# A change to a kernel

A Trainium2 kernel in raw Bass. Each change is traced through the code before it is run; then its result is given, and at the end why.

## The inputs

From the reference program:

~~~python
D_MODEL = 1024
BATCH = 1
SEQ = 1024
DEPTH = 1
HEAD_DIM = 64
ATTN_WIDTH = 3 * D_MODEL // 4
N_ATTN_HEADS = ATTN_WIDTH // HEAD_DIM
CONV_WIDTH = D_MODEL - ATTN_WIDTH
MIX_WIDTH = ATTN_WIDTH + CONV_WIDTH
IN_WIDTH = 4 * ATTN_WIDTH + 4 * CONV_WIDTH
CONV_K = 3
DILATED_PATTERNS = ((128, 1), (512, 4), (2048, 16))
BLOCK = 128
ROPE_THETA = 10000.0
NORM_EPS = 1e-6
N_MEM = 256
EPS = 1e-6
MLSTM_HEADS = 4
MLSTM_HEAD_DIM = D_MODEL // MLSTM_HEADS
MLSTM_DIM = MLSTM_HEADS * MLSTM_HEAD_DIM
MLSTM_CHUNK = 128
CONV_WIDTH_2 = 4
SGU_GROUPS = 8
SGU_GROUP_DIM = D_MODEL // SGU_GROUPS
SGU_DIM = SGU_GROUPS * SGU_GROUP_DIM
SGU_CHUNK = 128
N_BRANCH = 2
IN_WIDTHS = (2 * MLSTM_DIM, MLSTM_DIM, MLSTM_DIM, MLSTM_HEADS, MLSTM_HEADS, SGU_DIM, SGU_DIM, N_BRANCH * D_MODEL)
IN_DIM = sum(IN_WIDTHS)
SPLIT_POINTS = tuple(int(s) for s in np.cumsum(IN_WIDTHS)[:-1])
XATTN_HEADS = 4
XATTN_HEAD_DIM = D_MODEL // XATTN_HEADS
XATTN_DIM = XATTN_HEADS * XATTN_HEAD_DIM
def setup_inputs(seed=0):
    out = dict(first_inputs(seed))
    for name, value in second_inputs(seed + 1).items():
        if name != "x":
            out[name + "_2"] = value
    return out
def setup_inputs(seed=0):
    import zlib
    import numpy as np
    out = dict(_drawn_inputs(seed))
    spreads = {}
    factors = {'norm_post_g': 4.059,
     'norm_mix_g_2': 3.753,
     'b_gate_2': 8.0,
     'conv_b_2': 49.031,
     'mh_norm_g_2': 6.629,
     'sgu_norm_g_2': 8.0,
     'b_s_2': 5.117,
     'norm_x_g_2': 8.0,
     'norm_mem_g_2': 8.0,
     'norm_moe_g_2': 3.042,
     'b_rg_2': 34.19,
     'b_re_2': 19.67,
     'norm_f_g_2': 7.917}
    for name, (base, spread) in spreads.items():
        noise = np.random.default_rng([zlib.crc32(name.encode()), seed]).standard_normal(out[name].shape)
        drawn = base * np.exp(spread * noise) if base else spread * noise
        out[name] = __import__('jax').numpy.asarray(drawn.astype(out[name].dtype))
    for name, factor in factors.items():
        out[name] = (out[name] * factor).astype(out[name].dtype)
    return out
~~~

## The kernel

This version passes the check below. Parts that the changes do not touch are left out, as marked.

~~~python
from contextlib import ExitStack
import numpy as np
import concourse.bass as bass
from concourse import mybir
F32 = mybir.dt.float32
F32R = mybir.dt.float32r
I32 = mybir.dt.int32
U32 = mybir.dt.uint32
ALU = mybir.AluOpType
ACT = mybir.ActivationFunctionType
AX = mybir.AxisListType.X
P = 128
D = 1024
S = 1024
KC = D // P
NT = S // P
# ... lines 17 to 24 left out
MH, MD, MV = 4, 256, 257
NMEM = 256
NE, NG, EPG, FF = 32, 4, 8, 512
NEXTRA = 2 * S // P
NBLK = NE + NEXTRA
NOWHERE = 8 * S
ALIGN = 32
LINE = 128
# ... lines 33 to 63 left out
        self.sem, self.n = ctx.enter_context(nc.semaphore(name)), 0
# ... lines 65 to 70 left out
        self.nc, self.io, self.ctx, self.in_use = nc, io, ctx, []
        self.small = ctx.enter_context(nc.sbuf_tensor("const_small", [P, CONST_AT["cos"]], F32))
        self.const_in, self.const_rest = (ctx.enter_context(nc.semaphore(n)) for n in ("const_in", "const_rest"))
        self.dve_chain = Tally(nc, ctx, "dve_chain")
        self.act_chain = Tally(nc, ctx, "act_chain")
        self.pool_chain = Tally(nc, ctx, "pool_chain")
    def sem(self, name):
        self.in_use.append(self.nc.alloc_semaphore(name=name))
        return self.in_use[-1]
# ... lines 80 to 84 left out
    def const(self, name):
        return self.small[:, CONST_AT[name]:CONST_AT[name] + CONST_COLS[name]]
    def const_dram(self, name):
        return self.io["consts"][:, CONST_AT[name]:CONST_AT[name] + CONST_COLS[name]]
    def vstep(self, dve, ins):
        dve.wait_ge(self.dve_chain.sem, self.dve_chain.inc(ins))
# ... lines 91 to 95 left out
    def __init__(self, nc, stack, name, shape, side=None):
# ... lines 97 to 99 left out
    def __init__(self, c, stack, tag, sources, groups, R=12, pre=KC, first=None, side=None):
        nc, tag = c.nc, f"{tag}_w"
        self.c, self.tag, self.sources, self.groups, self.R, self.pre = c, tag, sources, groups, R, pre
# ... lines 103 to 135 left out
    def load(self, sp, q0=0, q1=None):
        for q in range(q0, 2 * len(self.sources) if q1 is None else q1):
            pieces, w = self.sources[q // 2]
            if q >= 2:
                sp.wait_ge(self.lo_done, 4 * (q - 1))
            at, k0 = 0, KC // 2 * (q % 2)
            for src in pieces:
                wide = src.shape[-1]
                sp.dma_start(self.half(q, w)[:, :, at:at + wide], src[:, k0:k0 + KC // 2, :]
                             ).then_inc(self.raw_in[q % 2], 16)
                at += wide
# ... lines 147 to 209 left out
        i, kind, a, w, t = weights.groups[g]
# ... lines 211 to 219 left out
def matmul_groups(pe, weights, hT, ps, n_banks, span=None, begun=0):
    for g in span or range(len(weights.groups)):
        i, kind, a, w, t = weights.groups[g]
# ... lines 223 to 270 left out
    weights = Weights(c, stack, "p1", sources, groups, R=11, pre=0)
    weights.at = at
# ... lines 273 to 295 left out
def project_first(c, weights, hT, q_dram, k_dram, v_dram, mixT, heads):
    nc, io = c.nc, c.io
# ... lines 298 to 300 left out
    x_t = io["x"].rearrange("(t p) d -> t p d", p=P)
    NB, SLOTS = 4, 4
    n_xs, n_x, n_sq, n_gain = mixT[:, 0:2, :], mixT[:, 2:2 + SLOTS, :], mixT[:, 6, :], mixT[:, 7, :]
    with ExitStack() as s:
        ss = s.enter_context(nc.sbuf_tensor("n1_ss", [P, 3, NT], F32))
        eps = s.enter_context(nc.sbuf_tensor("n1_eps", [P, 1], F32))
        pn = s.enter_context(nc.psum_tensor("n1_ps", [P, D], F32))
        g_in, x_in = c.sem("n1_g_in"), [c.sem(f"n1_x_in{b}") for b in range(SLOTS)]
        rms_ready, scaled, turned = c.sem("n1_rms"), c.sem("n1_scaled"), c.sem("n1_turned")
        rounded, rest, eps_ready = c.sem("n1_rounded"), c.sem("n1_rest"), c.sem("n1_eps")
# ... lines 311 to 317 left out
        pt = s.enter_context(nc.psum_tensor("p1_pt", [P, 2, BANK], F32))
# ... lines 319 to 326 left out
        NHB = BANK // HD
# ... lines 328 to 529 left out
    nc, io = c.nc, c.io
# ... lines 531 to 755 left out
    return Weights(c, stack, tag, sources, [], R=2 * KC, pre=2 * KC, side="right")
# ... lines 757 to 774 left out
def project_out(c, tag, weights, plain, cols, src, dst, gain, hT_lo=None, post_gain=None, next_weights=None, keep=None,
# ... lines 776 to 778 left out
    with ExitStack() as s:
# ... lines 780 to 786 left out
        ss = s.enter_context(nc.sbuf_tensor(f"{tag}_ss", [P, 6, NT], F32, side="right"))
        eps = s.enter_context(nc.sbuf_tensor(f"{tag}_eps", [P, 1], F32, side="right"))
# ... lines 789 to 794 left out
        pt = s.enter_context(nc.psum_tensor(f"{tag}_pt", [P, D], F32))
        g_in, x_in = c.sem(f"{tag}_g_in"), [c.sem(f"{tag}_x_in{b}") for b in range(2)]
        y_out = [c.sem(f"{tag}_y_out{b}") for b in range(2)]
        post_ready, y_ready, eps_ready = c.sem(f"{tag}_post"), c.sem(f"{tag}_y_ready"), c.sem(f"{tag}_eps_ready")
# ... lines 799 to 803 left out
        rms_ready, scaled, turned = c.sem(f"{tag}_rms"), c.sem(f"{tag}_scaled"), c.sem(f"{tag}_turned")
# ... lines 805 to 816 left out
        with nc.Block() as block:
# ... lines 818 to 945 left out
            def _(dve):
# ... lines 947 to 950 left out
                def scale(t):
# ... lines 952 to 1008 left out
def spatial_gate(c, weights, hT, ps, yb_dram, y_out):
    nc, io = c.nc, c.io
# ... lines 1011 to 1013 left out
    NB = 4
    yb_t = yb_dram.rearrange("(t p) d -> t p d", p=P)
    with ExitStack() as s:
# ... lines 1017 to 1019 left out
        gain = s.enter_context(nc.sbuf_tensor("sgu_gain", [P, D], F32))
        sq = s.enter_context(nc.sbuf_tensor("sgu_sq", [P, D], F32))
        ws = s.enter_context(nc.sbuf_tensor("sgu_ws", [P, 8, P], F32))
        bs = s.enter_context(nc.sbuf_tensor("sgu_bs", [P, 8], F32))
        ss = s.enter_context(nc.sbuf_tensor("sgu_ss", [P, 2 * NT], F32))
        eps = s.enter_context(nc.sbuf_tensor("sgu_eps", [P, 1], F32))
# ... lines 1026 to 1028 left out
        eps_ready, ws_ready, v_ready = c.sem("sgu_eps_ready"), c.sem("sgu_ws_ready"), c.sem("sgu_v_ready")
        rms_ready, gated = c.sem("sgu_rms"), c.sem("sgu_gated")
        gate_ready, mixed, mix_kept = c.sem("sgu_gate_ready"), c.sem("sgu_mixed"), c.sem("sgu_mix_kept")
        with nc.Block() as block:
# ... lines 1033 to 1061 left out
            def _(act):
                act.wait_ge(eps_ready, 1)
                weights.before(act, 0)
                for g in span:
                    i, kind, a, wd, t = groups[g]
# ... lines 1067 to 1082 left out
                    if g == per - 1:
                        nc.scalar.activation(ss[:, NT:], ss[:, 0:NT], ACT.Sqrt, scale=1.0 / D,
                                             bias=eps[:, :]).then_inc(rms_ready, 1)
            @block.vector
            def _(dve):
# ... lines 1088 to 1104 left out
                for g in range(per, 3 * per + 1):
# ... lines 1106 to 1112 left out
                    if g > per:
                        i, kind, a, wd, t = groups[g - 1]
# ... lines 1115 to 1123 left out
def output_gate(c, weights, hT, ps, og_dram, y_out, out):
    nc, io = c.nc, c.io
    groups = weights.groups
    span, halves, chunks = weights.part(*GATE_PANELS)
    NB = 4
    og_t = og_dram.rearrange("(t p) d -> t p d", p=P)
    with ExitStack() as s:
        og = s.enter_context(nc.sbuf_tensor("og", [P, NT, D], F32))
        ga = s.enter_context(nc.sbuf_tensor("og_gate", [P, NB, BANK], F32))
        gbias = s.enter_context(nc.sbuf_tensor("og_bias", [P, D], F32))
        gain = s.enter_context(nc.sbuf_tensor("og_gain", [P, D], F32))
        done, freed = weights.done, weights.freed
        bias_in, gate_ready, gated = c.sem("og_bias_in"), c.sem("og_gate_ready"), c.sem("og_gated")
        with nc.Block() as block:
# ... lines 1138 to 1153 left out
            def _(act):
                gates = 0
                weights.before(act, span.start)
                act.wait_ge(y_out, 16 * NT)
                for g in span:
                    i, kind, a, wd, t = groups[g]
# ... lines 1160 to 1172 left out
            def _(dve):
                dve.wait_ge(bias_in, 32)
                gates = 0
                for g in span:
                    i, kind, a, wd, t = groups[g]
# ... lines 1178 to 1193 left out
class FirstChunk:
    def __init__(self, c, stack):
        self.qk = stack.enter_context(c.nc.sbuf_tensor("ml_qk_first", [P, 2 * KC, P], F32, side="right"))
        self.v = stack.enter_context(c.nc.sbuf_tensor("ml_v_first", [P, MH, MV], F32, side="right"))
        stack.enter_context(c.nc.sbuf_tensor("ml_v_rest", [P, ALIGN - MH * MV % ALIGN - 4], F32, side="right"))
# ... lines 1199 to 1208 left out
class WideRows:
# ... lines 1210 to 1219 left out
    def load(self, engine, t):
        engine.dma_start(self.wide[:, t % 2, :], self.dram[t].rearrange("k h n -> (k h n)").partition_broadcast(P)
                         ).then_inc(self.landed[t % 2], 16)
# ... lines 1223 to 1226 left out
def project_qkv(c, weights, hT, ps, qk_dram, v_dram, wide_rows, chunks, cols, decay, og_out):
    nc, io = c.nc, c.io
# ... lines 1229 to 1231 left out
    NB, NSUB, TAPS = 4, 2 * D // P, 4
# ... lines 1233 to 1236 left out
    with ExitStack() as s:
# ... lines 1238 to 1259 left out
        with nc.Block() as block:
# ... lines 1261 to 1313 left out
            def _(act):
# ... lines 1315 to 1343 left out
                for g in span:
                    i, kind, a, wd, t = groups[g]
# ... lines 1346 to 1375 left out
            def _(dve):
# ... lines 1377 to 1391 left out
                one = c.const("ones")[0:MH, :]
# ... lines 1393 to 1430 left out
def mlstm(c, qk_dram, v_dram, wide_rows, chunks, cols, decay, og_dram, yb_dram, mT, next_weights, out, out_cols):
    nc, io = c.nc, c.io
    og_t, yb_t = og_dram.rearrange("(t p) d -> t p d", p=P), yb_dram.rearrange("(t p) d -> t p d", p=P)
    R = MD ** -0.5
    with ExitStack() as s:
# ... lines 1436 to 1444 left out
        sq = s.enter_context(nc.sbuf_tensor("ml_sq", [P, MD], F32))
        den = s.enter_context(nc.sbuf_tensor("ml_den", [P, 2], F32))
        ss = s.enter_context(nc.sbuf_tensor("ml_ss", [P, 3, MH], F32))
        eps = s.enter_context(nc.sbuf_tensor("ml_eps", [P, 1], F32))
        og = s.enter_context(nc.sbuf_tensor("ml_og", [P, 2, D], F32))
        yb = s.enter_context(nc.sbuf_tensor("ml_yb", [P, D], F32))
# ... lines 1451 to 1464 left out
        rms_ready, m_ready, m_kept = c.sem("ml_rms"), c.sem("ml_m_ready"), c.sem("ml_m_kept")
# ... lines 1466 to 1471 left out
        with nc.Block() as block:
# ... lines 1473 to 1494 left out
            def _(pool):
                ready = 0
# ... lines 1497 to 1499 left out
                pool.dma_start(yb[:, :], yb_t[0]).then_inc(yb_in, 16)
                for t in range(NT):
                    if t + 1 < NT:
# ... lines 1503 to 1507 left out
                        nc.gpsimd.tensor_tensor(m, m, yb[:, :], ALU.add).then_inc(m_ready, 1)
                        pool.wait_ge(m_ready, t + 1)
                        pool.dma_start(yb[:, :], yb_t[t + 1]).then_inc(yb_in, 16)
                    if t + 2 < NT:
                        pool.dma_start(og[:, t % 2, :], og_t[t + 2]).then_inc(og_in[t % 2], 16)
                    upto = next_weights.pre * (t + 1) // NT
                    next_weights.prepare(pool, ready, upto)
                    ready = upto
# ... lines 1516 to 1574 left out
            def _(dve):
# ... lines 1576 to 1618 left out
                def invert_rms(t):
                    dve.wait_ge(rms_ready, t + 1)
                    if t >= 1:
                        dve.wait_ge(rows_scaled, t)
                    nc.vector.reciprocal(ss[:, 2, :], ss[:, 1, :]).then_inc(rstd_ready, 1)
                def mix_last():
# ... lines 1625 to 1632 left out
                    nc.vector.tensor_tensor(hh[:, t % 2, :], hh[:, t % 2, :], yb[:, :], ALU.add).then_inc(m_ready, 1)
# ... lines 1634 to 1666 left out
            def _(act):
                def exps(t):
                    act.wait_ge(e_pre, t + 1)
                    nc.scalar.activation(e[:, :, :], e[:, :, :], ACT.Exp, scale=-1.0).then_inc(e_exp, 1)
                def keys(t):
# ... lines 1672 to 1674 left out
                    for h in range(MH):
                        nc.scalar.activation(kn[:, h * MD:(h + 1) * MD], p_t[:, h * MD:(h + 1) * MD],
                                             ACT.Copy, scale=cols[:, t, C_WS, h:h + 1]).then_inc(kn_ready, 1)
# ... lines 1678 to 1683 left out
                def keep_mixed(t):
                    act.wait_ge(m_turned, t + 1)
                    nc.scalar.activation(mT[:, :, t * P:(t + 1) * P], p_t[:, :].rearrange("p (k n) -> p k n", k=KC),
                                         ACT.Copy).then_inc(m_kept, 1)
                def out_high(t, signal):
                    act.wait_ge(m_kept, t + 1)
                    act.wait_ge(c_done, MH * (NT - 2))
                    nc.scalar.activation(out.m_hi[:, t, :, :], mT[:, :, t * P:(t + 1) * P], ACT.Copy).then_inc(signal, 1)
# ... lines 1692 to 1694 left out
                for t in range(NT):
# ... lines 1696 to 1703 left out
                    for h in range(MH):
                        act.wait_ge(h_ready, MH * t + h + 1)
                        if h == 0 and t >= 1:
                            act.wait_ge(rms_ready, t)
# ... lines 1708 to 1713 left out
                    nc.scalar.activation(ss[:, 1, :], ss[:, 0, :], ACT.Sqrt, scale=1.0 / MD, bias=eps[:, :]
                                         ).then_inc(rms_ready, 1)
# ... lines 1716 to 1730 left out
def memory_projections(c, weights, hT, ps, q_dram, qT, kT, v):
    nc, io = c.nc, c.io
# ... lines 1733 to 1735 left out
    NB, TM = 4, NMEM // P
    with ExitStack() as s:
# ... lines 1738 to 1742 left out
        gain = s.enter_context(nc.sbuf_tensor("nm_g", [P, D], F32))
        ss = s.enter_context(nc.sbuf_tensor("nm_ss", [P, 3, TM], F32))
        eps = s.enter_context(nc.sbuf_tensor("nm_eps", [P, 1], F32))
        pt = s.enter_context(nc.psum_tensor("nm_ps", [P, TM, D], F32))
        done, freed = weights.done, weights.freed
        q_out, q_in = [c.sem(f"xp_q_out{b}") for b in range(NB)], c.sem("xp_q_in")
        x_in, eps_ready, rms_ready, scaled = c.sem("nm_x_in"), c.sem("nm_eps"), c.sem("nm_rms"), c.sem("nm_scaled")
# ... lines 1750 to 1752 left out
        with nc.Block() as block:
# ... lines 1754 to 1757 left out
            def _(sp):
                for t in range(TM):
                    sp.dma_start(x[:, t, :], mem_t[t]).then_inc(x_in, 16)
                sp.dma_start(gain[:, :], io["norm_mem_g_2"].partition_broadcast(P)).then_inc(x_in, 16)
# ... lines 1762 to 1780 left out
            def _(act):
                weights.before(act, 0)
                act.wait_ge(eps_ready, 1)
                act.wait_ge(x_in, 16 * (TM + 1))
                for g, (i, kind, a, wd, t) in enumerate(groups):
                    if g in (0, 2):
                        u = g // 2
                        c.astep(act, nc.scalar.activation(junk[:, :], x[:, u, :], ACT.Square, accum_out=ss[:, 0, u:u + 1]))
                        nc.scalar.activation(ss[:, 1, u:u + 1], ss[:, 0, u:u + 1], ACT.Sqrt, scale=1.0 / D,
                                             bias=eps[:, :]).then_inc(rms_ready, 1)
                    if g in (5, 7):
                        u = (g - 5) // 2
                        act.wait_ge(turned, u + 1)
                        nc.scalar.activation(mnT.hi[:, :, memory_tile(u)], pt[:, u, :].rearrange("p (k n) -> p k n", k=KC),
                                             ACT.Copy).then_inc(rounded, 1)
# ... lines 1796 to 1806 left out
                    nc.scalar.activation(out, ps(g)[:, 0:wd], ACT.Copy).then_inc(freed, 1)
# ... lines 1808 to 1811 left out
            def _(dve):
                nc.vector.memset(eps[:, :], EPS).then_inc(eps_ready, 1)
                weights.take_first_los(dve)
                dve.wait_ge(x_in, 16 * (TM + 1))
                for t in range(TM):
                    dve.wait_ge(rms_ready, t + 1)
# ... lines 1818 to 1824 left out
def memory_attention(c, qT, kT, v, oT, next_weights):
    nc = c.nc
    steps = [(h, half, t) for h in range(4) for half in range(2) for t in range(4)]
    N, R = len(steps), MD ** -0.5
    with ExitStack() as s:
        pr = s.enter_context(nc.sbuf_tensor("xa_p", [P, 3, NMEM], F32))
        pT = s.enter_context(nc.sbuf_tensor("xa_pT", [P, 2, 2, BANK], F32))
        mx = s.enter_context(nc.sbuf_tensor("xa_max", [P, 4, N], F32))
        ps = s.enter_context(nc.psum_tensor("xa_ps", [P, 3, BANK], F32))
        pt = s.enter_context(nc.psum_tensor("xa_pt", [P, 2, BANK], F32))
# ... lines 1835 to 1837 left out
        with nc.Block() as block:
# ... lines 1839 to 1895 left out
            def _(act):
# ... lines 1897 to 1902 left out
                for i in range(N + 4):
                    if i < N:
# ... lines 1905 to 1907 left out
                        nc.scalar.activation(pr[:, i % 3, :], ps[:, i % 3, 0:NMEM], ACT.Exp, bias=mx[:, 1, i:i + 1],
                                             scale=R, accum_out=mx[:, 2, i:i + 1]).then_inc(expd, 1)
# ... lines 1910 to 1921 left out
def load_router(c, sp, wr, bias, w_in):
    io = c.io
    with c.nc.allow_non_contiguous_dma(reason="36 columns, once"):
        sp.dma_start(wr[:, :, 0:NG], by_rows(io["w_rg_2"], 0, NG)).then_inc(w_in, 16)
# ... lines 1926 to 1932 stand in the diff
        def sb(name, shape, dt=F32):
            return s.enter_context(nc.sbuf_tensor(f"rt_{name}", shape, dt))
        lg = sb("logits", [P, NT, NR])
        el, e4, e32 = sb("el", [P, NT, NE]), sb("e4", [P, NT, NG]), sb("e32", [P, NT, NE])
        both, oh = sb("oh12", [P, 2, NT, NE]), sb("oh", [P, NE, NT], F32R)
        earlier, every = sb("earlier", [P, P], F32R), sb("every", [P, P], F32R)
        of_group, seen = sb("of_group", [P, NT, NG]), sb("seen", [P, NE, NT])
        oh1, oh2 = both[:, 0, :, :], both[:, 1, :, :]
        gm, pg = sb("gmax", [P, NT]), sb("pgroup", [P, NT])
        idx, idx12 = sb("idx", [P, NT]), sb("idx12", [P, 2, NT])
        idx1, idx2 = idx12[:, 0, :], idx12[:, 1, :]
        rank, over, move = sb("rank", [P, 2, NT]), sb("over", [P, NE, NT]), sb("move", [P, NE])
        wide = sb("wide", [P, 2, NT, NE])
        v1, v2, r = sb("v1", [P, NT]), sb("v2", [P, NT]), sb("r", [P, NT])
        cnt_i, counts, padded, pend, start = sb("cnt_i", [P, NE], I32), sb("counts", [P, NE, NT]), sb("padded", [P, NE]), sb("pend", [P, NE]), sb("start", [P, NE])
        cmp = sb("cmp", [P, NEXTRA, NE])
        be, nb = sb("be", [P, NEXTRA]), sb("nb", [P, 1])
        dest_f, lo_i, lo, hi = sb("dest_f", [P, 2, NT]), sb("lo_i", [P, 2, NT], I32), sb("lo", [P, 2, NT]), sb("hi", [P, 2, NT])
# ... lines 1951 to 1956 stand in the diff
        pt = s.enter_context(nc.psum_tensor("rt_pt", [P, BANK], F32))
        pre, expd, chosen, cleared = c.sem("rt_pre"), c.sem("rt_expd"), c.sem("rt_chosen"), c.sem("rt_cleared")
        ranked, placed, tabled = c.sem("rt_ranked"), c.sem("rt_placed"), c.sem("rt_tabled")
        iota32 = c.const("iota32").rearrange("p (t e) -> p t e", t=NT)
        iota4 = iota32[:, :, 0:NG]
        def bc(x, n):
            return x.unsqueeze(2).to_broadcast([P, NT, n])
        def route_sp(sp):
            expert_weights.load(sp, 0, up=False)
            expert_weights.load(sp, 1)
        def route_pool(pool):
            nc.gpsimd.tensor_copy(every[:, :], c.const("ones")).then_inc(filled, 1)
            nc.gpsimd.tensor_copy(earlier[:, :], c.const("before")).then_inc(filled, 1)
# ... lines 1970 to 1972 left out
            nc.gpsimd.memset(xg[:, :, :], 0.0).then_inc(cleared, 1)
            pool.wait_ge(cleared, 1)
            pool.wait_ge(slots, 1)
        def route_pe(pe):
# ... lines 1977 to 1987 left out
        def route_act(act):
# ... lines 1989 to 1992 left out
        def route_dve(dve):
            V = nc.vector
            def step(ins):
                c.vstep(dve, ins)
# ... lines 1997 to 2004 left out
            V.tensor_tensor(e4[:, :, :], lg[:, :, 0:NG], bc(gm[:, :], NG), ALU.subtract).then_inc(pre, 1)
# ... lines 2006 to 2018 left out
            dve.wait_ge(expd, 2)
            step(V.tensor_scalar(r[:, :], v2[:, :], 1.0, None, ALU.add))
# ... lines 2021 to 2026 stand in the diff
                                      fresh[:, :, :].rearrange("p e t -> p (e t)"),
                                      pn[:, 0, :, :].rearrange("p e t -> p (e t)"), 0.0, ALU.mult, ALU.add))
            step(V.tensor_scalar(cnt_i[:, :], counts[:, :, NT - 1], float(P - 1), None, ALU.add))
            step(V.tensor_scalar(cnt_i[:, :], cnt_i[:, :], 7, 7, ALU.arith_shift_right, ALU.logical_shift_left))
            step(V.tensor_copy(padded[:, :], cnt_i[:, :]))
            step(V.tensor_scalar(padded[:, :], padded[:, :], -float(P), 0.0, ALU.add, ALU.max))
            step(V.tensor_tensor_scan(pend[:, :], c.const("ones")[:, 0:NE], padded[:, :], 0.0, ALU.mult, ALU.add))
# ... lines 2034 to 2055 left out
                V.scalar_tensor_tensor(d2[:, k, :, 0, :], c.const("tokid").unsqueeze(2).to_broadcast([P, NT, NBLK]),
                                       1.0, d2[:, k, :, k, :].bitcast(F32), ALU.add, ALU.mult)
            for i in range(4):
                k, t = 1 - i // 2, i % 2 * (NT // 2)
                V.tensor_tensor(d1[:, k * NT + t:k * NT + t + NT // 2, :],
                                c.const("iota").unsqueeze(1).to_broadcast([P, NT // 2, P]),
                                lo[:, k, t:t + NT // 2].unsqueeze(2).to_broadcast([P, NT // 2, P]), ALU.is_equal
                                ).then_inc(placed, 1)
            dve.wait_ge(tabled, 1)
            step(V.tensor_scalar(none[:, :], pt[:, 0:NBLK], 0.5, float(NOWHERE), ALU.is_lt, ALU.mult))
            V.scalar_tensor_tensor(slot_token[:, :], pt[:, 0:NBLK], -1.0, none[:, :], ALU.add, ALU.add
# ... lines 2067 to 2079 stand in the diff
                                 bounds_check=S - 1, oob_is_err=False).then_inc(landed, 16)
class ExpertWeights:
    def __init__(self, c, extra_expert):
        self.c, self.extra_expert, KF = c, extra_expert, FF // P
        self.w1s, self.w3s, self.w2s = [None, None], [None, None], [None, None]
# ... lines 2085 to 2088 left out
    def allocate(self, stack, j, up=False, down=False):
        nc = self.c.nc
        if up:
            self.w1s[j] = stack.enter_context(nc.sbuf_tensor(f"ex_w1_{j}", [P, KC * FF], F32))
            self.w3s[j] = stack.enter_context(nc.sbuf_tensor(f"ex_w3_{j}", [P, KC * FF], F32))
        if down:
            self.w2s[j] = stack.enter_context(nc.sbuf_tensor(f"ex_w2_{j}", [P, FF // P * D], F32))
# ... lines 2096 to 2098 left out
    def load(self, sp, b, up_lo=None, down_lo=None, up=True, down=True):
        if b < NE:
            at = slice(b, b + 1)
        else:
            at = bass.ds(sp.value_load(self.extra_expert[0:1, b - NE:b - NE + 1], min_val=0, max_val=NE - 1), 1)
        j = b % 2
        if up:
            if b >= 2:
                sp.wait_ge(up_lo, 4 * (b - 2) + 2)
            sp.dma_start(self.w1s[j][:, :], self.w1[at].rearrange("e p n -> (e p) n")).then_inc(self.w1_in[j], 16)
            if b >= 2:
                sp.wait_ge(up_lo, 4 * (b - 2) + 4)
            sp.dma_start(self.w3s[j][:, :], self.w3[at].rearrange("e p n -> (e p) n")).then_inc(self.w3_in[j], 16)
        if down:
# ... lines 2113 to 2119 stand in the diff
        n = 0
        for b in range(NB):
            for m, half in (("w1", 0), ("w1", 1)):
# ... lines 2123 to 2135 left out
        yield None, "turn_h", NB - 1, 0
        for half in range(2):
# ... lines 2138 to 2146 stand in the diff
        raws = {"w1": weights.w1s, "w3": weights.w3s, "w2": weights.w2s}
        raw_in = {"w1": weights.w1_in, "w3": weights.w3_in, "w2": weights.w2_in}
# ... lines 2149 to 2154 stand in the diff
        p_x = s.enter_context(nc.psum_tensor("ex_px", [P, D], F32))
        p_a = s.enter_context(nc.psum_tensor("ex_pa", [P, FF], F32))
        p_b = s.enter_context(nc.psum_tensor("ex_pb", [P, FF], F32))
        p_h = s.enter_context(nc.psum_tensor("ex_ph", [P, FF], F32))
# ... lines 2159 to 2165 stand in the diff
        y_ready = c.sem("ex_y_ready")
        r_gathers = c.sem("ex_rest_gathers")
        r_free, r_w_in, r_idx, r_x_in, r_x_turned, r_x_kept = (
            c.sem(f"ex_rest_{n}") for n in ("free", "w_in", "idx", "x_in", "x_turned", "x_kept"))
        r_a_done, r_a_ready, r_h_ready, r_h_turned, r_h_kept, r_y_done, r_y_ready, r_y_out = (
            c.sem(f"ex_rest_{n}") for n in ("a_done", "a_ready", "h_ready", "h_turned", "h_kept", "y_done", "y_ready",
                                            "y_out"))
# ... lines 2173 to 2175 left out
        def over_rest(eng, body):
            n = eng.value_load(n_rest[0:1, 0:1], min_val=0, max_val=NEXTRA - 1)
# ... lines 2178 to 2180 left out
                        body(3 * j + u)
        with nc.Block() as block:
# ... lines 2183 to 2188 stand in the diff
                    e = sp.value_load(weights.extra_expert[0:1, bass.ds(i + 1, 1)], min_val=0, max_val=NE - 1)
# ... lines 2190 to 2198 stand in the diff
                sp.wait_ge(all_stored, 1)
                combine_sp(sp)
            @block.gpsimd
            def _(pool):
                route_pool(pool)
                def gather(b):
# ... lines 2205 to 2239 stand in the diff
            @block.tensor
            def _(pe):
                route_pe(pe)
# ... lines 2243 to 2256 left out
                def up(n, b, half, ps, freed):
                    pe.wait_ge(up_lo, 4 * b + (2 if ps is p_b else 0) + half + 1)
# ... lines 2259 to 2274 left out
                def down(n, b, half):
                    pe.wait_ge(down_lo, 2 * b + half + 1)
                    if half == 0:
                        pe.wait_ge(h_lo, b + 1)
                        if b >= 1:
                            pe.wait_ge(y_ready, b)
# ... lines 2281 to 2300 left out
                def block_of_rest(i):
# ... lines 2302 to 2317 left out
                    pe.wait_ge(y_ready, NB)
# ... lines 2319 to 2326 left out
            def _(act):
                route_act(act)
                def round_hi(n):
# ... lines 2330 to 2334 left out
                    nc.scalar.activation(w_hi[:, n % RING, :], raw_half(n), ACT.Copy).then_inc(hi_done, 1)
                def keep_x(b):
                    act.wait_ge(x_turned, b + 1)
                    nc.scalar.activation(xT_hi[:, :], p_x[:, :], ACT.Copy).then_inc(x_hi, 1)
                def keep_h(b):
                    act.wait_ge(h_turned, b + 1)
                    nc.scalar.activation(hT_hi[:, :], p_h[:, :], ACT.Copy).then_inc(h_hi, 1)
# ... lines 2342 to 2345 left out
                    nc.scalar.activation(a[:, :], p_a[:, :], ACT.Silu).then_inc(a_ready, 1)
                def store(b, n):
# ... lines 2348 to 2354 stand in the diff
                keep_x(0)
                for n, m, b, half in steps():
# ... lines 2357 to 2367 left out
                def block_of_rest(i):
                    act.wait_ge(r_a_done, i + 1)
# ... lines 2370 to 2376 stand in the diff
                for j in range(2):
                    act.wait_ge(y_out[j], 16 * ((NB + 1 - j) // 2))
                act.sem_inc(all_stored, 1)
                combine_act(act)
            @block.vector
            def _(dve):
                route_dve(dve)
                def take_lo(n):
                    m, b, half = pieces[n]
                    dve.wait_ge(hi_done, n + 1)
                    nc.vector.tensor_tensor(w_lo[:, n % RING, :], raw_half(n), w_hi[:, n % RING, :].bitcast(F32),
                                            ALU.subtract).then_inc(down_lo if m == "w2" else up_lo, 1)
# ... lines 2389 to 2394 left out
                def gate(b, n):
# ... lines 2396 to 2413 left out
                def block_of_rest(i):
                    dve.wait_ge(r_x_turned, i + 1)
                    nc.vector.tensor_copy(xg[:, 1, :], p_x[:, :]).then_inc(r_x_kept, 1)
                    dve.wait_ge(r_a_ready, i + 1)
                    nc.vector.tensor_tensor(h[:, :], a[:, :], p_b[:, :], ALU.mult).then_inc(r_h_ready, 1)
                    dve.wait_ge(r_h_turned, i + 1)
# ... lines 2420 to 2477 stand in the diff
        self.hi, self.lo = hi, lo
INS = ["x", "norm_pre_g", "w_in", "conv_w", "w_out", "norm_post_g", "mem_2", "norm_mix_g_2", "w_in_2", "b_gate_2",
       "b_if_2", "conv_w_2", "conv_b_2", "mh_norm_g_2", "sgu_norm_g_2", "b_s_2", "w_out_2", "norm_x_g_2",
       "norm_mem_g_2", "w_xq_2", "w_xkv_2", "w_xo_2", "norm_moe_g_2", "w_rg_2", "b_rg_2", "w_re_2", "b_re_2", "w1_2",
       "w3_2", "w2_2", "norm_f_g_2"]
WHOLE = {"norm_pre_g", "w_in", "conv_w", "w_out", "norm_post_g", "norm_f_g_2"}
# ... lines 2484 to 2491 stand in the diff
    qk2, v2 = (nc.dram_tensor(n, shape, F32, kind="Internal").ap()
               for n, shape in (("qk2_columns", (NT, P, 2 * KC, P)), ("v2_rows", (S, D))))
    q3 = nc.dram_tensor("q3_columns", (KC, P, S), F32, kind="Internal").ap()
    with ExitStack() as ctx:
        c = Core(nc, io, ctx)
        def table(name, shape, dt=I32):
            return ctx.enter_context(nc.sbuf_tensor(name, shape, dt))
        gates = table("gates", [P, 2, NT], F32)
        slot_token, slot_row = table("slot_token", [P, NBLK]), table("slot_row", [P, NBLK])
        extra_expert, n_rest = table("extra_expert", [P, NEXTRA]), table("n_rest", [P, 1])
        with ExitStack() as late:
            with ExitStack() as front:
# ... lines 2504 to 2554 left out
                    memory_projections(c, memory, Halves(cols, hT_lo), banks, q3, plain, kT, v)
                weights = out_weights(c, front, "o3", io["w_xo_2"])
# ... lines 2557 to 2563 stand in the diff
                project_out(c, "o3", weights, plain, cols, x2, x3, io["norm_moe_g_2"], keep=xn, router=(wr, bias, logits),
                            early=lambda sp: expert_weights.load(sp, 0, down=False))
# ... lines 2566 to 2574 stand in the diff
    nc = bacc.Bacc("TRN2", target_bir_lowering=False, num_devices=1)
    arrays = {}
    for name in INS:
# ... lines 2578 to 2581 left out
    io = {n: nc.dram_tensor(n, a.shape, mybir.dt.from_np(a.dtype), kind="ExternalInput").ap() for n, a in arrays.items()}
    io["out"] = nc.dram_tensor("out", (S, D), F32, kind="ExternalOutput").ap()
# ... lines 2584 to 2586 left out
~~~

## The check

Each version is built for the chip and then run in the instruction-level simulator with its race detector on. The run must end, and the outputs must be finite and agree with the reference within bounds. A version can fail by a data race, a semaphore race, a deadlock, NaN or inf, wrong values, a read of memory that it has not written, or a refusal by the build. The simulator fills memory that was never written with NaN and refuses most reads of bytes that still belong to an earlier tile.

## Change 1, to the kernel above

~~~diff
--- before.py
+++ after.py
@@ -1926,7 +1926,7 @@
         sp.dma_start(wr[:, :, NG:], by_rows(io["w_re_2"], 0, NE)).then_inc(w_in, 16)
     sp.dma_start(bias[:, 0:NG], io["b_rg_2"].partition_broadcast(P)).then_inc(w_in, 16)
     sp.dma_start(bias[:, NG:], io["b_re_2"].partition_broadcast(P)).then_inc(w_in, 16)
-def route(c, expert_weights, pl, bias, gates, slot_token, slot_row, extra_expert, n_rest, xg):
+def route(c, expert_weights, pl, bias, gates, slot_token, slot_row, slot_sum, extra_expert, n_rest, xg):
     nc = c.nc
     NR = NG + NE
     with ExitStack() as s:
@@ -1951,6 +1951,7 @@
         d1, d2 = sb("d1", [P, 2 * NT, P], F32R), sb("d2", [P, 2, NT, 2, NBLK], F32R)
         fresh = sb("fresh", [P, NE, NT])
         none, row = sb("none", [P, NBLK]), sb("row", [P, NBLK])
+        spare_row, gates_ready = sb("spare_row", [P, 1]), c.sem("rt_gates_ready")
         slots, filled = c.sem("rt_slots"), c.sem("rt_filled")
         pk = s.enter_context(nc.psum_tensor("rt_pk", [P, 2, NE, NT], F32))
         pn = s.enter_context(nc.psum_tensor("rt_pn", [P, 2, NE, NT], F32))
@@ -2021,6 +2022,7 @@
             step(V.reciprocal(r[:, :], r[:, :]))
             step(V.tensor_tensor(gates[:, 0, :], pg[:, :], r[:, :], ALU.mult))
             step(V.tensor_tensor(gates[:, 1, :], gates[:, 0, :], v2[:, :], ALU.mult))
+            V.tensor_scalar(spare_row[:, :], c.const("tokid")[:, 0:1], float(S), None, ALU.add).then_inc(gates_ready, 1)
             dve.wait_ge(filled, 5)
             dve.wait_ge(ranked, 1)
             step(V.tensor_tensor_scan(counts[:, :, :].rearrange("p e t -> p (e t)"),
@@ -2067,13 +2069,15 @@
                                    ).then_inc(slots, 1)
             step(V.scalar_tensor_tensor(row[:, :], pt[:, NBLK:2 * NBLK], float(S), none[:, :], ALU.mult, ALU.add))
             step(V.scalar_tensor_tensor(slot_row[:, :], pt[:, 0:NBLK], -1.0, row[:, :], ALU.add, ALU.add))
+            step(V.scalar_tensor_tensor(row[:, :], pt[:, 0:NBLK], -1.0, none[:, :], ALU.add, ALU.add))
+            step(V.tensor_scalar(slot_sum[:, 0:NBLK], row[:, :], spare_row[:, :], None, ALU.min))
             step(V.tensor_tensor(cmp[:, :, :], pend[:, :].unsqueeze(1).to_broadcast([P, NEXTRA, NE]),
                                  c.const("blk")[:, 0:NEXTRA].unsqueeze(2).to_broadcast([P, NEXTRA, NE]), ALU.is_le))
             step(V.tensor_reduce(be[:, :], cmp[:, :, :], AX, ALU.add))
             step(V.tensor_scalar(extra_expert[:, :], be[:, :], float(NE - 1), None, ALU.min))
             step(V.tensor_scalar(nb[:, :], pend[:, NE - 1:NE], 1.0 / P, -1.0, ALU.mult, ALU.add))
             step(V.tensor_scalar(n_rest[:, :], nb[:, :], 0.0, None, ALU.max))
-        return route_sp, route_pool, route_pe, route_act, route_dve
+        return (route_sp, route_pool, route_pe, route_act, route_dve), gates_ready
 def gather_rows(nc, xg, xn, slot_token, b, landed):
     nc.gpsimd.indirect_dma_start(xg[:, b % 2, :], None, xn,
                                  bass.IndirectOffsetOnAxis(slot_token[:, b:b + 1].bitcast(U32), 0),
@@ -2113,7 +2117,7 @@
             if b >= 2:
                 sp.wait_ge(down_lo, 2 * (b - 2) + 2)
             sp.dma_start(self.w2s[j][:, :], self.w2[at].rearrange("e p n -> (e p) n")).then_inc(self.w2_in[j], 16)
-def experts(c, weights, xn, y_rows, slot_token, slot_row, n_rest, xg, x3, tail, gates, out, routing):
+def experts(c, weights, xn, sums, gate_rows, slot_token, slot_row, slot_sum, n_rest, xg, tail, gates, out, routing):
     nc = c.nc
     KF, HALF, RING, NB = FF // P, KC // 2 * FF, 4, NE + 1
     def steps():
@@ -2138,9 +2142,8 @@
             yield n, "w2", NB - 1, half
             n += 1
     pieces = {n: (m, b, half) for n, m, b, half in steps() if n is not None}
-    x, _, gain, x_in, gain_in = tail
-    route_sp, route_pool, route_pe, route_act, route_dve = routing
-    x_t = x3.rearrange("(t p) d -> t p d", p=P)
+    _, gain, _, gain_in = tail
+    (route_sp, route_pool, route_pe, route_act, route_dve), gates_ready = routing
     with ExitStack() as s:
         def sb(name, shape, dt=F32):
             return s.enter_context(nc.sbuf_tensor(f"ex_{name}", shape, dt))
@@ -2149,6 +2152,7 @@
         w_lo, y = sb("w_lo", [P, RING, HALF], F32R), sb("y", [P, 2, D])
         w_hi = sb("w_hi", [P, RING, HALF], F32R)
         idx = sb("idx", [P, LINE], I32)
+        slot_gate = idx[:, 8:8 + 3].bitcast(F32)
         xT_hi, xT_lo = sb("xT_hi", [P, D], F32R), sb("xT_lo", [P, D], F32R)
         hT_hi, hT_lo = sb("hT_hi", [P, FF], F32R), sb("hT_lo", [P, FF], F32R)
         a, h = sb("a", [P, FF]), sb("h", [P, FF])
@@ -2159,7 +2163,9 @@
         p_y = s.enter_context(nc.psum_tensor("ex_py", [P, D], F32))
         hi_done, up_lo, down_lo, used = (c.sem(f"ex_{n}") for n in ("hi_done", "up_lo", "down_lo", "used"))
         y_out, g_in, all_stored = [c.sem(f"ex_y_out{j}") for j in range(2)], [c.sem(f"ex_g_in{j}") for j in range(2)], c.sem("ex_all_stored")
-        combine_sp, combine_act, combine_dve = combine(c, s, tail, y_rows, gates, out, y[:, 0, :])
+        gate_in, gates_out = [c.sem(f"ex_gate_in{j}") for j in range(2)], c.sem("ex_gates_out")
+        r_gate_in = c.sem("ex_rest_gate_in")
+        combine_sp, combine_act, combine_dve = combine(c, s, tail, sums, out, y[:, 0, :])
         x_turned, x_hi, x_lo = c.sem("ex_x_turned"), c.sem("ex_x_hi"), c.sem("ex_x_lo")
         a_ready, h_ready = c.sem("ex_a_ready"), c.sem("ex_h_ready")
         h_turned, h_hi, h_lo = c.sem("ex_h_turned"), c.sem("ex_h_hi"), c.sem("ex_h_lo")
@@ -2183,6 +2189,10 @@
             @block.sync
             def _(sp):
                 route_sp(sp)
+                sp.wait_ge(gates_ready, 1)
+                with nc.allow_non_contiguous_dma(reason="one gate a token, once"):
+                    sp.dma_start(gate_rows.rearrange("(k t p) o -> p (k t) o", k=2, p=P),
+                                 gates[:, :, :].rearrange("p k t -> p (k t)").unsqueeze(2)).then_inc(gates_out, 16)
                 for b in range(2, NB):
                     weights.load(sp, b, up_lo, down_lo)
                 def load(i):
@@ -2190,9 +2200,6 @@
                     sp.wait_ge(r_free, i + 1)
                     for m, w in (("w1", weights.w1), ("w3", weights.w3), ("w2", weights.w2)):
                         sp.dma_start(raws[m][0][:, :], w[bass.ds(e, 1)].rearrange("e p n -> (e p) n")).then_inc(r_w_in, 16)
-                for t in range(NT):
-                    sp.wait_ge(up_lo, 4 * NE - (2 if t < NT // 2 else 0))
-                    sp.dma_start(x[t], x_t[t]).then_inc(x_in[t], 16)
                 sp.wait_ge(down_lo, 2 * NE)
                 sp.dma_start(gain, c.io["norm_f_g_2"].partition_broadcast(P)).then_inc(gain_in, 16)
                 over_rest(sp, load)
@@ -2205,35 +2212,54 @@
                     if b >= 2:
                         pool.wait_ge(x_turned, b - 1)
                     gather_rows(nc, xg, xn, slot_token, b, g_in[b % 2])
+                def gather_gates(b):
+                    if b == 0:
+                        pool.wait_ge(gates_out, 16)
+                    if b >= 2:
+                        pool.wait_ge(y_ready, b - 1)
+                    nc.gpsimd.indirect_dma_start(slot_gate[:, b % 2:b % 2 + 1], None, gate_rows,
+                                                 bass.IndirectOffsetOnAxis(slot_row[:, b:b + 1].bitcast(U32), 0),
+                                                 bounds_check=2 * S - 1, oob_is_err=False).then_inc(gate_in[b % 2], 16)
                 def scatter(b):
                     pool.wait_ge(y_ready, b + 1)
-                    nc.gpsimd.indirect_dma_start(y_rows, bass.IndirectOffsetOnAxis(slot_row[:, b:b + 1].bitcast(U32), 0),
-                                                 y[:, b % 2, :], None, bounds_check=2 * S - 1, oob_is_err=False
-                                                 ).then_inc(y_out[b % 2], 16)
+                    if b >= 1:
+                        pool.wait_ge(y_out[(b - 1) % 2], 16 * ((b - 1) // 2 + 1))
+                    nc.gpsimd.indirect_dma_start(sums, bass.IndirectOffsetOnAxis(slot_sum[:, b:b + 1].bitcast(U32), 0),
+                                                 y[:, b % 2, :], None, bounds_check=S + P - 1, oob_is_err=True,
+                                                 compute_op=ALU.add).then_inc(y_out[b % 2], 16)
                 gather(0)
                 gather(1)
+                gather_gates(0)
+                gather_gates(1)
                 gather(2)
                 for n, m, b, half in steps():
                     if m == "turn_x" and b + 2 < NB:
                         gather(b + 2)
                     if m == "w1" and half == 1 and b >= 2:
                         scatter(b - 2)
+                        gather_gates(b)
                 scatter(NB - 2)
                 scatter(NB - 1)
                 def regather(i):
                     pool.wait_ge(r_free, i + 1)
                     nc.gpsimd.tensor_copy(idx[:, 0:1], slot_token[:, bass.ds(i + NB, 1)])
-                    nc.gpsimd.tensor_copy(idx[:, 1:2], slot_row[:, bass.ds(i + NB, 1)]).then_inc(r_idx, 1)
+                    nc.gpsimd.tensor_copy(idx[:, 1:2], slot_row[:, bass.ds(i + NB, 1)])
+                    nc.gpsimd.tensor_copy(idx[:, 2:3], slot_sum[:, bass.ds(i + NB, 1)]).then_inc(r_idx, 1)
                     pool.wait_ge(r_idx, i + 1)
                     pool.sem_inc(r_gathers, 1)
                     nc.gpsimd.indirect_dma_start(xg[:, 0, :], None, xn,
                                                  bass.IndirectOffsetOnAxis(idx[:, 0:1].bitcast(U32), 0),
                                                  bounds_check=S - 1, oob_is_err=False).then_inc(r_x_in, 16)
+                    nc.gpsimd.indirect_dma_start(slot_gate[:, 2:3], None, gate_rows,
+                                                 bass.IndirectOffsetOnAxis(idx[:, 1:2].bitcast(U32), 0),
+                                                 bounds_check=2 * S - 1, oob_is_err=False).then_inc(r_gate_in, 16)
                     pool.wait_ge(r_y_ready, i + 1)
                     pool.sem_inc(r_gathers, 1)
-                    nc.gpsimd.indirect_dma_start(y_rows, bass.IndirectOffsetOnAxis(idx[:, 1:2].bitcast(U32), 0),
-                                                 y[:, 0, :], None, bounds_check=2 * S - 1, oob_is_err=False
-                                                 ).then_inc(r_y_out, 16)
+                    for j in range(2):
+                        pool.wait_ge(y_out[j], 16 * ((NB + 1 - j) // 2))
+                    nc.gpsimd.indirect_dma_start(sums, bass.IndirectOffsetOnAxis(idx[:, 2:3].bitcast(U32), 0),
+                                                 y[:, 0, :], None, bounds_check=S + P - 1, oob_is_err=True,
+                                                 compute_op=ALU.add).then_inc(r_y_out, 16)
                 over_rest(pool, regather)
                 for j in range(2):
                     pool.wait_ge(y_out[j], 16 * ((NB + 1 - j) // 2))
@@ -2348,7 +2374,9 @@
                     act.wait_ge(used, n + 1)
                     if b >= 2:
                         act.wait_ge(y_out[b % 2], 16 * (b // 2))
-                    nc.scalar.activation(y[:, b % 2, :], p_y[:, :], ACT.Copy).then_inc(y_ready, 1)
+                    act.wait_ge(gate_in[b % 2], 16 * (b // 2) + 16)
+                    nc.scalar.activation(y[:, b % 2, :], p_y[:, :], ACT.Copy, scale=slot_gate[:, b % 2:b % 2 + 1]
+                                         ).then_inc(y_ready, 1)
                 done_at = {b: n + 1 for n, (m, b, half) in pieces.items() if m == "w1" and half == 1}
                 for n in range(3):
                     round_hi(n)
@@ -2370,7 +2398,8 @@
                     nc.scalar.activation(a[:, :], p_a[:, :], ACT.Silu).then_inc(r_a_ready, 1)
                     act.wait_ge(r_y_done, i + 1)
                     act.wait_ge(y_out[0], 16 * ((NB + 1) // 2))
-                    nc.scalar.activation(y[:, 0, :], p_y[:, :], ACT.Copy).then_inc(r_y_ready, 1)
+                    act.wait_ge(r_gate_in, 16 * i + 16)
+                    nc.scalar.activation(y[:, 0, :], p_y[:, :], ACT.Copy, scale=slot_gate[:, 2:3]).then_inc(r_y_ready, 1)
                     act.wait_ge(r_y_out, 16 * i + 16)
                     act.sem_inc(r_free, 1)
                 over_rest(act, block_of_rest)
@@ -2420,58 +2449,42 @@
                     nc.vector.tensor_copy(a[:, :], p_h[:, :]).then_inc(r_h_kept, 1)
                 over_rest(dve, block_of_rest)
                 combine_dve(dve)
-def combine_buffers(c, weights, xg):
-    x = [w[1][:, t * D:(t + 1) * D] for w in (weights.w1s, weights.w3s) for t in range(NT // 2)]
-    y = [w[0][:, t * D:(t + 1) * D] for w in (weights.w1s, weights.w3s, weights.w2s) for t in range(NT // 2)]
-    y += [weights.w2s[1][:, t * D:(t + 1) * D] for t in (1, 2)] + [xg[:, t, :] for t in range(2)]
-    return x, y, weights.w2s[1][:, 0:D], [c.sem(f"cb_x_in{t}") for t in range(NT)], c.sem("cb_gain_in")
-def combine(c, stack, tail, y_rows, gates, out, sq):
-    nc, io = c.nc, c.io
-    x, y, gain, x_in, gain_in = tail
+def combine_buffers(c, weights):
+    x = [w[0][:, t * D:(t + 1) * D] for w in (weights.w1s, weights.w3s) for t in range(NT // 2)]
+    return x, weights.w2s[1][:, 0:D], [c.sem(f"cb_x_in{t}") for t in range(NT)], c.sem("cb_gain_in")
+def combine(c, stack, tail, sums, out, sq):
+    nc = c.nc
+    x, gain, x_in, gain_in = tail
     out_t = out.rearrange("(t p) d -> t p d", p=P)
     ss = stack.enter_context(nc.sbuf_tensor("cb_ss", [P, 3, NT], F32))
     eps = stack.enter_context(nc.sbuf_tensor("cb_eps", [P, 1], F32))
-    eps_ready, added, rms_ready, ready = (c.sem(f"cb_{n}") for n in ("eps", "added", "rms", "ready"))
-    y_in = [c.sem(f"cb_y_in{t}") for t in range(NT)]
+    eps_ready, rms_ready, ready = (c.sem(f"cb_{n}") for n in ("eps", "rms", "ready"))
     out_done = c.sem("cb_out_done")
+    def load(engine, t):
+        engine.dma_start(x[t], sums[t * P:(t + 1) * P, :]).then_inc(x_in[t], 16)
     def combine_sp(sp):
-        for t in range(NT):
-            sp.dma_start(y[2 * t], y_rows[t * P:(t + 1) * P, :]).then_inc(y_in[t], 16)
+        for t in range(0, NT, 2):
+            load(sp, t)
         for t in range(NT):
             sp.wait_ge(ready, t + 1)
             sp.dma_start(out_t[t], x[t]).then_inc(out_done, 16)
         sp.wait_ge(out_done, 16 * NT)
     def combine_act(act):
-        for t in range(NT):
-            act.dma_start(y[2 * t + 1], y_rows[S + t * P:S + (t + 1) * P, :]).then_inc(y_in[t], 16)
+        for t in range(1, NT, 2):
+            load(act, t)
         act.wait_ge(eps_ready, 1)
         for t in range(NT):
-            act.wait_ge(added, t + 1)
+            act.wait_ge(x_in[t], 16)
             c.astep(act, nc.scalar.activation(sq, x[t], ACT.Square, accum_out=ss[:, 0, t:t + 1]))
             nc.scalar.activation(ss[:, 1, t:t + 1], ss[:, 0, t:t + 1], ACT.Sqrt, scale=1.0 / D, bias=eps[:, :]
                                  ).then_inc(rms_ready, 1)
     def combine_dve(dve):
         nc.vector.memset(eps[:, :], EPS).then_inc(eps_ready, 1)
         dve.wait_ge(gain_in, 16)
-        def add(t):
-            xx = x[t]
-            dve.wait_ge(x_in[t], 16)
-            dve.wait_ge(y_in[t], 32)
-            c.vstep(dve, nc.vector.scalar_tensor_tensor(xx, y[2 * t], gates[:, 0, t:t + 1], xx,
-                                                        ALU.mult, ALU.add))
-            nc.vector.scalar_tensor_tensor(xx, y[2 * t + 1], gates[:, 1, t:t + 1], xx, ALU.mult, ALU.add
-                                           ).then_inc(added, 1)
-        def norm(t):
-            xx = x[t]
+        for t in range(NT):
             dve.wait_ge(rms_ready, t + 1)
             c.vstep(dve, nc.vector.reciprocal(ss[:, 2, t:t + 1], ss[:, 1, t:t + 1]))
-            nc.vector.scalar_tensor_tensor(xx, xx, ss[:, 2, t:t + 1], gain, ALU.mult, ALU.mult
-                                           ).then_inc(ready, 1)
-        for t in range(NT):
-            add(t)
-            if t >= 1:
-                norm(t - 1)
-        norm(NT - 1)
+            nc.vector.scalar_tensor_tensor(x[t], x[t], ss[:, 2, t:t + 1], gain, ALU.mult, ALU.mult).then_inc(ready, 1)
     return combine_sp, combine_act, combine_dve
 class Halves:
     def __init__(self, hi, lo):
@@ -2484,8 +2497,10 @@
 def build(nc, io):
     def scratch(name, rows):
         return nc.dram_tensor(name, (rows, D), F32, kind="Internal").ap()
-    x1, x2, x3, xn = (scratch(f"{n}_rows", S) for n in ("x1", "x2", "x3", "xn"))
-    og, yb, y_rows = scratch("og_rows", S), scratch("yb_rows", S), scratch("y_rows", 2 * S)
+    x1, x2, xn = (scratch(f"{n}_rows", S) for n in ("x1", "x2", "xn"))
+    og, yb, sums = scratch("og_rows", S), scratch("yb_rows", S), scratch("sums_rows", S + P)
+    x3 = sums[0:S, :]
+    gate_rows = nc.dram_tensor("gate_rows", (2 * S, 1), F32, kind="Internal").ap()
     q1, k1, v1 = (nc.dram_tensor(n, shape, F32, kind="Internal").ap()
                   for n, shape in (("q1_columns", (AW // P, P, S)), ("k1_columns", (AW // P, P, S)),
                                    ("v1_rows", (S, AW))))
@@ -2557,7 +2572,8 @@
                 memory_attention(c, plain, kT, v, plain, weights)
                 expert_weights = ExpertWeights(c, extra_expert)
                 expert_weights.allocate(late, 0, up=True)
-                bias = late.enter_context(nc.sbuf_tensor("rt_bias", [P, LINE], F32))[:, 0:NG + NE]
+                bias_slots = late.enter_context(nc.sbuf_tensor("rt_bias", [P, LINE], F32))
+                bias, slot_sum = bias_slots[:, 0:NG + NE], bias_slots[:, 64:64 + NBLK].bitcast(I32)
                 logits = late.enter_context(nc.psum_tensor("rt_scores", [P, NT, 64], F32))
                 wr = front.enter_context(nc.sbuf_tensor("rt_w", [P, KC, NG + NE], F32, side="right"))
                 front.enter_context(nc.sbuf_tensor("rt_w_rest", [P, LINE - KC * (NG + NE) % LINE], F32, side="right"))
@@ -2566,9 +2582,10 @@
             expert_weights.allocate(late, 0, down=True)
             expert_weights.allocate(late, 1, up=True, down=True)
             xg = late.enter_context(nc.sbuf_tensor("ex_x", [P, 2, D], F32))
-            routing = route(c, expert_weights, logits, bias, gates, slot_token, slot_row, extra_expert, n_rest, xg)
-            tail = combine_buffers(c, expert_weights, xg)
-            experts(c, expert_weights, xn, y_rows, slot_token, slot_row, n_rest, xg, x3, tail, gates, io["out"], routing)
+            routing = route(c, expert_weights, logits, bias, gates, slot_token, slot_row, slot_sum, extra_expert, n_rest, xg)
+            tail = combine_buffers(c, expert_weights)
+            experts(c, expert_weights, xn, sums, gate_rows, slot_token, slot_row, slot_sum, n_rest, xg, tail, gates,
+                    io["out"], routing)
 def kernel(**inputs):
     import concourse.bacc as bacc
     from concourse.bass_utils import run_bass_kernel_spmd as run
~~~

### Trace

1. Hunks in order.
 - `route` takes `slot_sum`. It adds `spare_row` [P,1] and the semaphore `gates_ready`, and returns a pair.
 - DVE gains one `tensor_scalar` into `spare_row` after the gates.
 - DVE gains two steps after `slot_row`: `row` is rewritten, then `slot_sum[:, 0:NBLK]`.
 - `experts` gets `sums` and `gate_rows`. It adds `slot_gate = idx[:, 8:11]` and the semaphores `gate_in[2]`, `gates_out`, `r_gate_in`.
 - SP writes `gates` to `gate_rows` and no longer loads `x` early.
 - Pool gains `gather_gates`, an accumulating scatter into `sums`, and a third index copy plus a gate gather in `regather`.
 - ACT scales `p_y` by `slot_gate`.
 - `combine` loads the finished sums into `w1s[0]` and `w3s[0]`; `added`, `y_in` and both multiply-adds go.
 - `build` makes `sums` S+P = 1152 rows with `x3 = sums[0:S]`, and `gate_rows` (2048, 1). `slot_sum` lives in columns 64:112 of the bias tile.

2. Space and views. NBLK = 32 + 16 = 48, so `bias_slots[:, 64:64 + NBLK]` is columns 64 to 111 of 128, and the bias uses 0 to 35. These are disjoint. `slot_gate` is columns 8 to 10 of `idx`, while the indices use 0 to 2. The only new SBUF name is `spare_row`, 4 bytes a partition before padding, so no space sum is needed.

3. Is `gates` complete when SP stores it? The two gate writes are `step(...)`, each waited by DVE through `c.vstep`. The next DVE instruction is `V.tensor_scalar(spare_row...).then_inc(gates_ready, 1)`. SP has `sp.wait_ge(gates_ready, 1)`, so both gate columns have landed. The destination view `(k t p) o -> p (k t) o` is [128, 16, 1], and the source is [128, 16, 1] after `unsqueeze(2)`. Row k*1024 + t*128 + p gets gates[p,k,t], which agrees with the row numbering token + S*k of `slot_row`.

4. The slot sums. `row` becomes `pt - 1 + none`: a token for a filled slot, or -1 + 8192 = 8191 for an empty one. `spare_row` is tokid column 0 plus 1024. If tokid column 0 is p, as its use as `tokid + 1` suggests, the minimum gives the token or 1024 + p. The largest value is 1151 = `S + P - 1`, so the bound holds. Empty slots go to different rows on different partitions, so indices do not repeat in one scatter provided each token appears once in a block. Each new DVE step follows a waited one, and the old `row` has been read by the `slot_row` step.

5. Accumulating scatters. The Trainium skill on DMA states that an accumulate reads its destination and writes it later with nothing held in between, so the earlier DMA's semaphore must be awaited. Scatter b waits `y_out[(b - 1) % 2]` at 16*((b-1)//2 + 1): b = 1 waits `y_out[0]` for 16, b = 2 waits `y_out[1]` for 16, b = 32 waits `y_out[1]` for 256. Scatter 31 is the sixteenth on index 1, giving 256. The scatters are chained. In the rest loop both `y_out` waits precede the scatter (272 and 256), and the previous rest scatter is behind `r_free`, incremented by ACT after `r_y_out`.

6. `gather_gates` for b >= 2. It overwrites `slot_gate[:, b % 2]`, last read by the activation of block b-2. `pool.wait_ge(y_ready, b - 1)` counts that activation: for b = 2 the value 1 is block 0's store, for b = 32 the value 31 is block 30's. ACT waits `gate_in[b % 2]` at 16*(b//2) + 16: 16 for b = 0, 272 for b = 32, the seventeenth even gather. The counts agree. No cycle appears, because store b needs a gather issued during block b's "w1" steps, which needs only store b-2.

7. `gather_gates(0)` and `(1)`: who writes the index that they read? The read is `bass.IndirectOffsetOnAxis(slot_row[:, b:b + 1].bitcast(U32), 0)`. On Pool the sequence is `route_pool` ending with `pool.wait_ge(slots, 1)`, then `gather(0)`, `gather(1)`, which have no wait for b < 2, then `gather_gates(0)` with only `pool.wait_ge(gates_out, 16)`. On DVE the sequence is `slot_token` with `.then_inc(slots, 1)`, then `step(... row ...)`, then `step(... slot_row ...)`. So `slots` reaches 1 before `slot_row` is written.

8. Could `gates_out` cover it? It comes from the SP store, which waits `gates_ready`. That increment sits on the `spare_row` instruction, before `dve.wait_ge(filled, 5)`, the scans, the table matmuls and `slots`. It is earlier than `slot_row`, not later. `dve_chain` is waited on by DVE in `vstep`, not by Pool in any printed line between `slots` and the gather. `gather(0)` and `gather(1)` only increment `g_in`, which Pool does not await there. Previously Pool's first reader of `slot_row` was `scatter(0)`, behind `pool.wait_ge(y_ready, 1)`, which depends on the expert work that DVE does after `route_dve`. The new reader is ahead of any such wait. Hence Pool's read of `slot_row[:, 0:1]` and `[:, 1:2]` and DVE's write are unordered: a race on SBUF. If the read comes first, the offsets are unwritten bytes.

9. `slot_sum` by contrast is first read by `scatter(0)`, behind `y_ready`, after DVE has run on past the route. That order holds.

10. Empty slots in the gate gather. `slot_row` of an empty slot is out of the bound 2*S - 1, with `oob_is_err=False`, so that partition of `slot_gate` is not written. No printed line sets columns 8:11 of `idx` first. ACT would scale `p_y` by whatever lies there, possibly NaN, into y and then into a spare row. The spare rows 1024 to 1151 of `sums` are also accumulated onto without any printed first write. Neither reaches `out`, since the combine reads only rows below S. It is a possible second fault, as NaN or as an unwritten read, but ACT's first such use comes after step 8's access.

11. The rest loop. `regather` puts `.then_inc(r_idx, 1)` on the third copy and waits for it before the gathers. Only the last copy's completion is named; Pool's instruction queue is FIFO, and each core handles its own partitions in turn. This place is weaker than the finding.

12. Combine. `x` is now slot 0 of w1 and w3, loaded after SP's `all_stored`, and on ACT after the `y_out` waits and the rest loop's `r_y_out` waits. ACT's square waits `x_in[t]`, and DVE follows `rms_ready`. The removed `added` and `y_in` waits went with their producers.

13. Weighing. The unordered read of `slot_row` by the first two gate gathers is present on every run and comes first. The unwritten gates and spare rows come later. The forecast is a data race reported on `slot_row`, with NaN or an unwritten read as the alternative.

Verdict before the run: it fails with a data race (chance of passing: 6 in 100).

### Result

The version failed with a data race.

~~~text
RaceCondition: Single-core race (core 0)
READ(slot_row) without proper synchronization with prior op WRITE(slot_row) which is DVE instruction #1249, but this READ is only synchronized with DVE instructions through #1247.
Prior Instruction I-22126 : DVE TensorScalarPtr wait:S[dve_chain]>=357 out=[dt.int32@slot_row_set:[[48, 128], [1, 48]]] in=[dt.float32@rt_pt_set:[[512, 128], [1, 48]], -1, dt.float32@rt_row_set:[[48, 128], [1, 48]]] op0=AluOpType.add reverse0=False op1=AluOpType.add reverse1=False apply_transpose=False is_tensor_scalar_addr=False is_scalar_tensor_tensor=True is_tensor_tensor_scan=False negate_second_output=False  update:S[dve_chain]++1
Current Instruction I-16937 :  PL DMACopy out=[dt.float32@ex_idx_set+8:[[128, 128], [1, 1]]] in=[dt.float32@gate_rows_set:[[1, 2048], [1, 1]], dt.uint32@slot_row_set:[[48, 128], [1, 1]], R[Pool_val_2047_16935]] queue=qPoolDynamic mode=Copy oob_is_err=False cce_op=AluOpType.bypass single_packet=False ant_dge_precooked=False  update:S[ex_gate_in0]+=16
~~~

## Trying a fix

Step 7 found it: DVE #1249 writes `slot_row`, while Pool's gate gather I-16937 is synchronized only through #1247, likely the `slots` increment on `slot_token`. `slots` must also count `slot_row`. Step 10 found the unwritten `slot_gate` and spare rows of `sums`, which are zeroed too.

~~~diff
--- before.py
+++ after.py
@@ -1974,5 +1974,5 @@
             nc.gpsimd.memset(xg[:, :, :], 0.0).then_inc(cleared, 1)
             pool.wait_ge(cleared, 1)
-            pool.wait_ge(slots, 1)
+            pool.wait_ge(slots, 2)
         def route_pe(pe):
             pe.wait_ge(filled, 2)
@@ -2069,5 +2069,7 @@
                                    ).then_inc(slots, 1)
             step(V.scalar_tensor_tensor(row[:, :], pt[:, NBLK:2 * NBLK], float(S), none[:, :], ALU.mult, ALU.add))
-            step(V.scalar_tensor_tensor(slot_row[:, :], pt[:, 0:NBLK], -1.0, row[:, :], ALU.add, ALU.add))
+            V.scalar_tensor_tensor(slot_row[:, :], pt[:, 0:NBLK], -1.0, row[:, :], ALU.add, ALU.add
+                                   ).then_inc(slots, 1)
+            dve.wait_ge(slots, 2)
             step(V.scalar_tensor_tensor(row[:, :], pt[:, 0:NBLK], -1.0, none[:, :], ALU.add, ALU.add))
             step(V.tensor_scalar(slot_sum[:, 0:NBLK], row[:, :], spare_row[:, :], None, ALU.min))
@@ -2166,4 +2168,5 @@
         gate_in, gates_out = [c.sem(f"ex_gate_in{j}") for j in range(2)], c.sem("ex_gates_out")
         r_gate_in = c.sem("ex_rest_gate_in")
+        gates_cleared, spare_in = c.sem("ex_gates_cleared"), c.sem("ex_spare_in")
         combine_sp, combine_act, combine_dve = combine(c, s, tail, sums, out, y[:, 0, :])
         x_turned, x_hi, x_lo = c.sem("ex_x_turned"), c.sem("ex_x_hi"), c.sem("ex_x_lo")
@@ -2216,4 +2219,6 @@
                     if b == 0:
                         pool.wait_ge(gates_out, 16)
+                        nc.gpsimd.memset(slot_gate[:, :], 0.0).then_inc(gates_cleared, 1)
+                        pool.wait_ge(gates_cleared, 1)
                     if b >= 2:
                         pool.wait_ge(y_ready, b - 1)
@@ -2228,4 +2233,6 @@
                                                  y[:, b % 2, :], None, bounds_check=S + P - 1, oob_is_err=True,
                                                  compute_op=ALU.add).then_inc(y_out[b % 2], 16)
+                pool.dma_start(sums[S:S + P, :], xg[:, 0, :]).then_inc(spare_in, 16)
+                pool.wait_ge(spare_in, 16)
                 gather(0)
                 gather(1)
~~~

Pool now waits for two `slots` increments, the second on the `slot_row` write, before any gate gather. DVE waits for the same count, so the later `row` write stays ordered. The spare-row copy reads the zeroed `xg` and completes before `gather(0)` overwrites it. The gate memset completes before its gathers. Two semaphores and no SBUF are added. The main risks are left-out uses of `slots` and a hidden fault in the accumulating scatters or the combine. Chance of passing: 77 in 100.

The patched version passed the check.

The run confirms that `slots` counted to 2 closes the race; the patched version was not run on a chip. It cures the fault, with more order than needed: `gather(0)` and `gather(1)` read only `slot_token`, yet now also wait for `slot_row`. The wait could stand in `gather_gates(0)`. That `slot_gate` and the spare rows were unwritten rests partly on left-out lines, and no run tested the zeroing alone.

## Why change 1 failed

Engines run independently and meet only through semaphores, as the Trainium skill's overview states. A wait therefore covers a table only if it is met at or after that table's own write. Before the change, the first reader of `slot_row` was `scatter(0)`, behind `y_ready`, which depends on DVE work after `route_dve`. A chip could be harmed too, since the gather could use offsets not yet written; not run.

The trace in hindsight. Steps 7 and 8 decided it, and both hold. One statement is false. Step 6 says the gather "needs only store b-2"; from b = 3 on, Pool also passes `scatter(b - 2)` first, which waits `y_out` for scatter b-3. No cycle follows from that.

Step 10's possible second fault, unset gates and spare rows, never showed in a message. The patched version zeroes both in the same patch as the cure. Step 11's doubt about the three index copies stands unchanged in the patched version, where the check raised no objection; that does not settle it for a chip.

To carry over. When a change makes an engine read a table earlier than its first reader did before, check that the waits ahead of the new read, directly or through other semaphores, cannot all be passed before that table's own write has completed. A count that the write of a neighbouring table reaches first is not enough.
